# A change to a kernel

A Trainium2 kernel in raw Bass. Each change is traced through the code before it is run; then its result is given, and at the end why.

## The inputs

From the reference program:

~~~python
D_MODEL = 1024
BATCH = 1
SEQ = 256
DEPTH = 1
HEAD_DIM = 64
ROT_FRACTION = 4
ROPE_THETA = 500000.0
DSA_HEADS = D_MODEL // 2 // HEAD_DIM
DSA_KV_RANK = 128
IDX_HEADS = 8
IDX_DIM = 32
DSA_TOPK_MAX = 256
NSA_HEADS = D_MODEL // 2 // HEAD_DIM
NSA_KV_GROUPS = 2
CMP_LEN = 32
CMP_STRIDE = 16
CMP_HIDDEN = 256
SEL_BLOCK = 64
SEL_COUNT = 16
WINDOW = 512
N_GROUPS = 4
EXPERTS_PER_GROUP = 8
N_EXPERTS = N_GROUPS * EXPERTS_PER_GROUP
EXPERT_TOPK = 2
D_EXPERT = 256
Q_BLOCK = 128
NORM_EPS = 1e-6
NEG_INF = -1e30
TINY = 1e-30
IN_PROJ_COLS = (DSA_HEADS * HEAD_DIM + DSA_KV_RANK + IDX_HEADS * IDX_DIM + IDX_HEADS + IDX_DIM
                + NSA_HEADS * HEAD_DIM + 6 * NSA_KV_GROUPS * HEAD_DIM + 3 * NSA_HEADS + 2 * D_MODEL)
kernel_name = 'hybrid_dsa_nsa_hmoe_block'
~~~

The reference program's inputs, by name, type and shape:

~~~text
x: float32 [1, 256, 1024]
c: float32 [1, 1024]
positions: int32 [1, 256]
w_ada: float32 [1, 1024, 6144]
b_ada: float32 [1, 6144]
g_norm1: float32 [1, 1024]
w_in: float32 [1, 1024, 4288]
g_kv_latent: float32 [1, 128]
w_kv_up: float32 [1, 128, 1024]
pe_cmp_k: float32 [1, 32, 64]
pe_cmp_v: float32 [1, 32, 64]
w_cmp1_k: float32 [1, 2048, 256]
w_cmp2_k: float32 [1, 256, 64]
w_cmp1_v: float32 [1, 2048, 256]
w_cmp2_v: float32 [1, 256, 64]
w_up_a: float32 [1, 512, 1024]
w_up_b: float32 [1, 512, 1024]
w_out: float32 [1, 1024, 1024]
g_norm2: float32 [1, 1024]
w_router_group: float32 [1, 1024, 4]
b_router_group: float32 [1, 4]
w_router_expert: float32 [1, 1024, 32]
b_router_expert: float32 [1, 32]
w_expert_gate: float32 [1, 32, 1024, 256]
w_expert_up: float32 [1, 32, 1024, 256]
w_expert_down: float32 [1, 32, 256, 1024]
g_final: float32 [1024]
~~~

## The kernel

This version passes the check below. Parts that the changes do not touch are left out, as marked.

~~~python
from contextlib import ExitStack
import numpy as np
import concourse.bass as bass
from concourse import mybir
F32 = mybir.dt.float32
F32R = mybir.dt.float32r
I32 = mybir.dt.int32
ALU = mybir.AluOpType
ACT = mybir.ActivationFunctionType
AX = mybir.AxisListType.X
P = 128
D = 1024
S = 256
KD = D // P
M = S // P
# ... lines 16 to 27 left out
EXPERTS, EXPERT_GROUPS = 32, 4
PER_GROUP = EXPERTS // EXPERT_GROUPS
FF = 256
# ... lines 31 to 46 left out
CH = 256
WINC = [(c, min(c + CH, MG)) for c in range(0, MG, CH)]
RING = 7
HI_SLOTS = 2
SLOTS = 64
# ... lines 52 to 57 stand in the diff
    act, dve = "act", "dve"
    def score(kind, m):
        return [(f"S{kind}{m}_{n}", dve) for n in range(2 * (m + 1))]
    def turn(kind, m):
        return [(f"T{kind}{m}_{n}", act) for n in range(2 * (m + 1))]
    def mg(n):
        return [(f"mg{n}", act)]
# ... lines 65 to 67 left out
    o += mg(0) + [("kvT", dve)] + mg(1) + [(f"kvp{n}", act) for n in range(4)]
    o += [("iqT", act), ("ikT", act), ("cmpx", act), ("qbT0", act), ("qbT1", act), ("ksT", act), ("kwT", act)]
    o += mg(2) + [(f"il{n}", act) for n in range(8)]
    o += [("cmp1", dve)] + mg(3) + [("cmpT", dve), ("cmp2", dve), ("sc0", dve), ("sc1", dve)]
# ... lines 72 to 87 stand in the diff
    o = []
    for name, _ in ORDER:
        if name[:3] == "ada":
            o += [(name, "ada", 4 * int(name[3:]) + j) for j in range(4)]
# ... lines 92 to 97 left out
        elif name in ("up0", "up4"):
# ... lines 99 to 106 left out
def hi_buffer(kind, n):
    if kind == "win":
        return n % 3
    if kind == "mg":
        return n % 2
# ... lines 112 to 118 stand in the diff
                 w_expert_up, w_expert_down, g_final, out):
    base = (nc.sbuf_base + 63) // 64 * 64
# ... lines 121 to 124 left out
        def __call__(self, name, shape, dt=F32):
# ... lines 126 to 131 left out
        return nc.alloc_sbuf_tensor_at(name, shape, dt, offset=at)
# ... lines 133 to 135 left out
    ident = keep("ident", [P, P])
    ones = keep("ones", [P, P])
    tri = keep("tri", [P, P])
# ... lines 139 to 143 left out
    A2 = keep("A2", [P, KD])
# ... lines 145 to 147 left out
    tiny = keep("tiny", [P, 64])
# ... lines 149 to 151 left out
    x1 = keep("x1", [P, M, D])
# ... lines 153 to 192 left out
    rows = place("rows", [P, P], F32, pT_at[0] + 4096)
# ... lines 194 to 227 left out
    diag2 = e("diag2", [P, D])
    x1n = e("x1n", [P, M, D])
    x1hi = e("x1hi", [P, M, D], F32R)
# ... lines 231 to 239 stand in the diff
    sig = e("sig", [P, FF])
    act_rows = e("act_rows", [P, FF])
    aT = e("aT", [P, 2, 2 * SLOTS])
    yhi = e("yhi", [P, D], F32R)
    ylo = e("ylo", [P, D], F32R)
    route = e("route", [P, M, 36])
    r4 = e("r4", [P, 6, M, EXPERT_GROUPS])
# ... lines 247 to 253 stand in the diff
    most = e("most", [P, 1])
    mosti = e("mosti", [P, 1], I32)
    with ExitStack() as ctx:
        bank = [ctx.enter_context(nc.psum_tensor(f"bank{n}", [P, 512], F32)) for n in range(8)]
        def sem(name):
            return ctx.enter_context(nc.semaphore(name))
        x_in = sem("x_in")
        rows_in = sem("rows_in")
        more_rows_in = sem("more_rows_in")
        pos_in = sem("pos_in")
        kv_w_in = sem("kv_w_in")
        cmp_w_in = sem("cmp_w_in")
# ... lines 266 to 271 stand in the diff
        wlo_pool = sem("wlo_pool")
        wlo_dve = sem("wlo_dve")
# ... lines 274 to 291 left out
        rms_ready = sem("rms_ready")
# ... lines 293 to 318 left out
        mlanded = [sem(f"mlanded{n}") for n in range(MRING)]
        pick_ready = sem("pick_ready")
        xg_done = sem("xg_done")
        xgT_act = sem("xgT_act")
        xgT_dve = sem("xgT_dve")
        gu_done = sem("gu_done")
        tanh_g = sem("tanh_g")
        a_ready = sem("a_ready")
        turned = sem("turned")
        aT_ready = sem("aT_ready")
        put_done = sem("put_done")
        put_ready = sem("put_ready")
# ... lines 331 to 333 left out
        sc_done = sem("sc_done")
        sc_drained = sem("sc_drained")
# ... lines 336 to 341 stand in the diff
            return sum(1 for _, who in ORDER[:INDEX[name] + 1] if who == engine)
        def made(eng, name):
            eng.wait_ge(product_done, INDEX[name] + 1)
        def drained(eng, name):
            who = ORDER[INDEX[name]][1]
            eng.wait_ge({"act": act_drained, "dve": dve_drained, "late": late_drained}[who], drains_until(name, who))
# ... lines 348 to 352 left out
            def do(self, ins):
                ins.then_inc(self.s, 1)
                self.n += 1
            def settle(self):
                self.eng.wait_ge(self.s, self.n)
        def chunk(kind, n):
            return ring[:, CHUNK_AT[kind, n] % RING, :]
# ... lines 360 to 362 left out
        def split_part(kind, n):
            return whi[hi_buffer(kind, n)], ring_lo[:, CHUNK_AT[kind, n] % RING, :]
        def split_ready(eng, kind, n):
            mine = [c for c in SPLITS[:SPLITS.index((kind, n)) + 1] if by_pool(*c) == by_pool(kind, n)]
            eng.wait_ge(wlo_pool if by_pool(kind, n) else wlo_dve, len(mine))
        def user(kind, n):
            return CHUNKS[CHUNK_AT[kind, n]][0]
        def low_part(eng, kind, n):
            eng.wait_ge(whi_ready, SPLITS.index((kind, n)) + 1)
            hi, lo = split_part(kind, n)
            wd = WINC[n][1] - WINC[n][0] if kind == "win" else CH
# ... lines 374 to 376 left out
        def chunk_source(kind, n):
            if kind == "ada":
                return w_ada[:, n * CH:(n + 1) * CH].rearrange("(k p) n -> p k n", p=P)
            if kind == "win":
                lo, hi = WINC[n]
# ... lines 382 to 393 left out
        E = RING + HI_SLOTS
# ... lines 395 to 400 left out
        def gate_up_weights(j4, k):
            at = MSLOTS[PIECES * j4]
            t, at = (ring, at) if at < E else (extra, at - E)
            return t[:, at:at + 2, k * CH:(k + 1) * CH]
# ... lines 405 to 410 stand in the diff
                        made(sp, "Tdsa0_1")
                        sp.dma_start(xr[:, :, :], x[0].rearrange("(m p) d -> p m d", p=P)).then_inc(x_again, 16)
                    if (kind, n) == ("win", 2):
                        sp.dma_start(w_kv[:, :], w_kv_up[0]).then_inc(kv_w_in, 16)
                        for j, w in enumerate((w_cmp2_k, w_cmp2_v)):
                            sp.dma_start(w2[:, j, :, :], w[0].rearrange("(t p) d -> p t d", p=P)).then_inc(cmp_w_in, 16)
                        sp.dma_start(wr[:, :, 0:EXPERT_GROUPS], w_router_group[0].rearrange("(k p) n -> p k n", p=P)).then_inc(router_in, 16)
                        sp.dma_start(wr[:, :, EXPERT_GROUPS:], w_router_expert[0].rearrange("(k p) n -> p k n", p=P)).then_inc(router_in, 16)
                        sp.dma_start(brow[:, 0:EXPERT_GROUPS], b_router_group[0].partition_broadcast(P)).then_inc(router_in, 16)
                        sp.dma_start(brow[:, EXPERT_GROUPS:], b_router_expert[0].partition_broadcast(P)).then_inc(router_in, 16)
                    if at >= RING:
                        made(sp, CHUNKS[at - RING][0])
                    src = chunk_source(kind, n)
                    dst = chunk(kind, n)[:, 0:src.shape[1] * src.shape[2]]
                    sp.dma_start(dst.rearrange("p (k n) -> p k n", k=src.shape[1]), src).then_inc(landed[at % RING], 16)
                def piece(i, n):
                    q = n % PIECES
                    if q < 2:
                        w = w_expert_gate if q == 0 else w_expert_up
                        src = w[bass.ds(i, 1)].rearrange("o (k p) n -> p (o k) n", p=P)
                        dst = mslot(n).rearrange("p (k n) -> p k n", k=KD)
                    else:
                        src = w_expert_down[bass.ds(i, 1)].rearrange("o (k p) n -> p (o k) n", p=P)
# ... lines 434 to 446 left out
                def stream(r, first):
                    with sp.Fori(first, EXPERTS // 4) as it:
                        for b in range(2):
                            done = r * (EXPERTS // 2) + it * 2 + (b - 1)
                            sp.wait_ge(gu_done, done)
# ... lines 452 to 454 left out
                            sp.wait_ge(down_done, done)
# ... lines 456 to 458 left out
                sp.wait_ge(most_ready, 1)
                count = sp.value_load(mosti[0:1, 0:1], min_val=0, max_val=S)
                with sp.Fori(1, ROUNDS) as r:
                    with sp.If(count > r * SLOTS):
# ... lines 463 to 471 stand in the diff
                g.memset(ones[:, :], 1.0).then_inc(consts, 1)
                g.memset(tri[:, :], 1.0).then_inc(consts, 1)
# ... lines 474 to 491 left out
                for kind, n in SPLITS:
                    if kind == "upb" and n == 0:
                        g.wait_ge(o_hi, 1)
                        g.tensor_tensor(oblo[:, :, :], obT[:, :, :], obhi[:, :, :].bitcast(F32), ALU.subtract).then_inc(ob_lo, 1)
# ... lines 496 to 498 left out
                g.memset(acc[:, :, :], 0.0).then_inc(acc_zero, 1)
                g.wait_ge(x1n_ready, 1)
                g.wait_ge(hi_ready, 1)
                g.tensor_tensor(x1lo[:, :, :], x1n[:, :, :], x1hi[:, :, :].bitcast(F32), ALU.subtract).then_inc(lo_ready, 1)
            ALL_CONSTS = 8 + 5
            @block.scalar
            def _(act):
# ... lines 506 to 512 stand in the diff
                    act.wait_ge(recip_ms, n)
                    act.activation(t, t, ACT.Sqrt).then_inc(rms_ready, 1)
                drained(act, "rows")
                act.activation(condT[:, :], cols[:, R_C:R_C + KD], ACT.Tanh, scale=0.5).then_inc(tanh_c, 1)
                act.wait_ge(x_in, 16)
                for m in range(M):
# ... lines 519 to 523 left out
                    else:
                        step.do(ins)
# ... lines 526 to 532 stand in the diff
                        made(act, user(*before[-1]))
# ... lines 534 to 539 stand in the diff
                    name = f"xT{n}"
                    if n % 2:
                        made(act, name)
                        for kk in range(2):
                            k = 2 * n + kk
                            ins = act.activation(hT[:, k, :], bank_of(name)[:, kk * S:kk * S + S], ACT.Identity,
                                                 scale=A1[:, k:k + 1], bias=modT[:, k:k + 1])
# ... lines 547 to 554 stand in the diff
                    made(act, name)
                    act.activation(dst, src, ACT.Copy).then_inc(act_drained, 1)
                def win(n):
                    lo, hi = WINC[n]
                    w = hi - lo
                    copy_out(f"win{n}", xp[:, :, lo:hi], bank_of(f"win{n}")[:, 0:M * w].rearrange("p (m n) -> p m n", m=M))
                def mg(n):
                    made(act, f"mg{n}")
                    act.activation(gT[:, 2 * n:2 * n + 2, :], bank_of(f"mg{n}")[:, :].rearrange("p (t n) -> p t n", t=2),
                                   ACT.Tanh, scale=0.5).then_inc(act_drained, 1)
                    if n + 2 < KD:
                        high_part("mg", n + 2)
# ... lines 567 to 589 left out
                for n in range(4):
                    m, half = n // 2, n % 2
# ... lines 592 to 703 left out
                act.dma_start(gfbc[:, :], g_final.partition_broadcast(P)).then_inc(gf_in, 16)
                act.wait_ge(x1n_ready, 1)
                act.activation(x1hi[:, :, :], x1n[:, :, :], ACT.Copy).then_inc(hi_ready, 1)
                act.wait_ge(rt_shift, 1)
# ... lines 708 to 735 stand in the diff
                rounds(0)
# ... lines 737 to 749 stand in the diff
            def _(dve):
                step = Steps(dve, dve_step)
                do, settle = step.do, step.settle
# ... lines 753 to 760 left out
                drain_done(dve.tensor_copy(cols[:, :], bank_of("rows")[:, 0:R_END]))
# ... lines 762 to 766 left out
                dve.wait_ge(rms_ready, 1)
# ... lines 768 to 797 left out
                for n, row in enumerate((11, 10)):
                    src = trig[:, row, :].rearrange("p (m f) -> p m f", m=M)
# ... lines 800 to 803 left out
                def ada(n):
                    made(dve, f"ada{n}")
                    drain_done(dve.tensor_copy(adaR[n % 2][:, :], bank_of(f"ada{n}")[:, 0:CH]))
                def adt(n):
                    made(dve, f"adt{n}")
                    drain_done(dve.tensor_tensor(modT[:, 8 * n:8 * n + 8].rearrange("p (q c) -> p c q", c=2),
                                                 bank_of(f"adt{n}")[:, 0:2 * P].rearrange("p (c q) -> p c q", c=2)[:, :, 0:P:32],
                                                 cols[:, R_BADA + 8 * n:R_BADA + 8 * n + 8].rearrange("p (q c) -> p c q", c=2), ALU.add))
                def hT_low(n):
                    dve.wait_ge(h_hi, 1 + HT_ORDER.index(n))
                    s = slice(2 * n, 2 * n + 2)
                    dve.tensor_tensor(hTlo[:, s, :], hT[:, s, :], hThi[:, s, :].bitcast(F32), ALU.subtract).then_inc(h_lo, 1)
# ... lines 816 to 822 left out
                dve.memset(tiny[:, 60:61], 0.0).then_inc(mod1_ready, 1)
                for n in (0, 2):
                    name = f"xT{n}"
                    made(dve, name)
                    for kk in range(2):
                        k = 2 * n + kk
# ... lines 829 to 837 stand in the diff
                    cosv = table[:, 0].unsqueeze(2).to_broadcast([P, M, heads, rot])
# ... lines 839 to 873 left out
                for n in range(2):
                    pe = cols[:, (R_PEK, R_PEV)[n]:(R_PEK, R_PEV)[n] + CMP_TILES]
                    for gi in range(GROUPS):
                        src = cx[:, n, gi, :]
# ... lines 878 to 947 left out
                def scores(u):
# ... lines 949 to 965 left out
                def normalise(u):
                    kind, m = UNITS[u]
                    nk = P * (m + 1)
                    p, so = probs[u % 2], 4 * (u % 2)
                    dve.wait_ge(unit_exp, u + 1)
                    do(dve.reciprocal(stats[:, so + 3, :], stats[:, so + 2, :]))
                    settle()
                    if kind != "dsa":
                        branch = 1 if kind == "sel" else 2
                        for par in range(2):
                            s = stats[:, so + 3, par * PAIRS:(par + 1) * PAIRS]
                            do(dve.tensor_tensor(s, s, gates[:, m, 3 * par + branch:3 * HEADS:6], ALU.mult))
                        settle()
                    dve.tensor_tensor(p[:, :, 0:nk], p[:, :, 0:nk], stats[:, so + 3, :].unsqueeze(2).to_broadcast([P, HEADS, nk]),
                                      ALU.mult).then_inc(unit_probs, 1)
                index_scores()
                scores(0)
                scores(1)
                normalise(0)
                normalise(1)
                scores(2)
# ... lines 987 to 1005 stand in the diff
                for k in range(KD):
                    ins = dve.tensor_scalar(diag[:, k * P:(k + 1) * P], ident[:, :], modT[:, 16 + k:17 + k], 0.5, ALU.mult, ALU.mult)
                ins.then_inc(diag_ready, 1)
                drained(dve, "adt5")
# ... lines 1010 to 1015 left out
                dve.tensor_reduce(wshs[:, :], wsh[:, :, :].rearrange("p k n -> p n k"), AX, ALU.add).then_inc(shift_ready, 1)
                low_part(dve, "upa", 0)
                dve.wait_ge(o_hi, 2)
                dve.tensor_tensor(oalo[:, :, :], oaT[:, :, :], oahi[:, :, :].bitcast(F32), ALU.subtract).then_inc(oa_lo, 1)
                low_part(dve, "upa", 1)
                def merged_low(t):
                    dve.wait_ge(mT_hi, t + 1)
                    dve.tensor_tensor(mTlo[:, t, :], mT[:, t, :], mThi[:, t, :].bitcast(F32), ALU.subtract).then_inc(gates_ready, 1)
# ... lines 1024 to 1127 left out
                drain_done(dve.scalar_tensor_tensor(slot[:, :, 0:EXPERTS], bank_of("pos")[:, 0:2 * EXPERTS].rearrange("p (m n) -> p m n", m=M),
                                                    1.0, sel[:, :, 0:EXPERTS], ALU.add, ALU.mult))
                dve.tensor_copy(mosti[:, :], most[:, :]).then_inc(most_ready, 1)
                drained(dve, "pos")
                do(dve.tensor_scalar_add(slot[:, :, 0:EXPERTS], slot[:, :, 0:EXPERTS], -1.0))
# ... lines 1133 to 1149 stand in the diff
                    for n in range(4):
                        dve.wait_ge(sc_done, 4 * s + n + 1)
                        av = acc[:, n // 2, (n % 2) * 512:(n % 2) * 512 + 512]
# ... lines 1153 to 1188 stand in the diff
                    dve.wait_ge(sc_drained, 4 * last + 4)
                    scatter_out(last)
                picks(0, 0)
                dve.memset(aT[:, :, :], 0.0).then_inc(aT_ready, 1)
                dve.memset(yw[1][:, :], 0.0).then_inc(put_ready, 1)
                dve.memset(putT[1][:, :].bitcast(F32), 0.0).then_inc(sc_drained, 4)
                dve.wait_ge(sc_drained, 4)
                dve.wait_ge(acc_zero, 1)
                dve.wait_ge(aT_ready, 1)
                dve.wait_ge(put_ready, 1)
                dve.wait_ge(most_ready, 1)
                count = dve.value_load(mosti[0:1, 0:1], min_val=0, max_val=S)
# ... lines 1201 to 1207 left out
                for m in range(M):
                    do(dve.tensor_tensor(acc[:, m, :], acc[:, m, :], gt2bc[:, :], ALU.mult))
# ... lines 1210 to 1219 stand in the diff
                    n = INDEX[name]
                    if n >= 8:
                        drained(pe, ORDER[n - 8][0])
# ... lines 1223 to 1230 stand in the diff
                def ada(n, apart=False):
                    b = begin(f"ada{n}")
                    steps = [(q, k) for q in range(4) for k in range(KD)] if apart else [(q, k) for k in range(KD) for q in range(4)]
                    for q, k in steps:
                        if k == 0:
                            arrived(pe, "ada", 4 * n + q)
                        w = chunk("ada", 4 * n + q).rearrange("p (k n) -> p k n", k=KD)
                        ins = pe.matmul(b[32 * q:32 * q + 32, 0:CH], condB[:, k, :], w[:, k, :], start=(k == 0),
                                        stop=(k == KD - 1), tile_position=(0, 32 * q))
                    done(ins)
                def adt(n):
                    b = begin(f"adt{n}")
                    drained(pe, f"ada{n}")
                    for t in range(2):
                        ins = pe.transpose(b[:, t * P:(t + 1) * P], adaR[n % 2][:, t * P:(t + 1) * P], ident[:, :])
                    done(ins)
# ... lines 1247 to 1261 left out
                    return ins
                def win(n):
# ... lines 1264 to 1274 stand in the diff
                def mg(n):
                    b = begin(f"mg{n}")
                    split_ready(pe, "mg", n)
                    w = [v.rearrange("p (k n) -> p k n", k=KD) for v in split_part("mg", n)]
                    for t in range(2):
                        ins = cross(b[:, t * S:(t + 1) * S], lambda k: [v[:, k, t * P:(t + 1) * P] for v in w],
                                    lambda k: [v[:, k, :] for v in (hThi, hTlo)])
                    done(ins)
# ... lines 1283 to 1307 left out
                for n in range(4):
                    m, half = n // 2, n % 2
# ... lines 1310 to 1377 left out
                def scores(u):
                    kind, m = UNITS[u]
                    nk = P * (m + 1)
                    per = PAIRS // (m + 1)
                    for blk in range(m + 1):
                        banks = [begin(f"S{kind}{m}_{2 * blk + par}") for par in range(2)]
                        for j in range(per):
                            for par in range(2):
                                i = blk * per + j
                                g = (2 * i + par) // (HEADS // GROUPS)
                                r = slice(par * HD, (par + 1) * HD)
                                q = (qaT if kind == "dsa" else qbT)[r, i, m * P:(m + 1) * P]
                                k = kaT[r, i, 0:nk] if kind == "dsa" else (ksT if kind == "sel" else kwT)[r, g, 0:nk]
                                ins = pe.matmul(banks[par][:, j * nk:(j + 1) * nk], q, k, start=True, stop=True, tile_position=(par * HD, 0))
                                if j == per - 1:
                                    done(ins)
# ... lines 1394 to 1450 left out
                scores(2)
                mg(5)
# ... lines 1453 to 1475 stand in the diff
                pe.wait_ge(diag_ready, 1)
                for n in range(2):
                    b = begin(f"gb{n}")
                    done(pe.matmul(b[:, :], ones[:, :], diag[:, n * 512:n * 512 + 512], start=True, stop=True))
# ... lines 1480 to 1521 left out
                    router(m, range(6))
# ... lines 1523 to 1553 stand in the diff
                    for j in range(2):
                        pe.wait_ge(mlanded[PIECES * (2 * b + j) + 2], 16 * (its + 1))
                    for n in range(2):
                        for t in range(2):
                            for j in range(2):
                                w = mslot(PIECES * (2 * b + j) + 2).rearrange("p (k n) -> p k n", k=2)
                                ins = pe.matmul(bank[4 + n][j * SLOTS:(j + 1) * SLOTS, :], aT[:, t, j * SLOTS:(j + 1) * SLOTS],
                                                w[:, t, n * 512:n * 512 + 512], start=(t == 0), stop=(t == 1))
                    ins.then_inc(down_done, 1)
                def scatter(s, b, m):
                    pe.wait_ge(ylo_ready, s + 1)
                    for half in range(2):
                        n = 2 * m + half
                        pe.wait_ge(sc_drained, 4 * s + 3 + n)
                        for q, y in enumerate((yhi, ylo)):
                            ins = pe.matmul(bank[6 + n % 2][:, :], putT[b][:, m * P:(m + 1) * P],
# ... lines 1570 to 1604 stand in the diff
                pe.wait_ge(most_ready, 1)
                count = pe.value_load(mosti[0:1, 0:1], min_val=0, max_val=S)
# ... lines 1607 to 1633 left out
~~~

## The check

Each version is built for the chip and then run in the instruction-level simulator with its race detector on. The run must end, and the outputs must be finite and agree with the reference within bounds. A version can fail by a data race, a semaphore race, a deadlock, NaN or inf, wrong values, a read of memory that it has not written, or a refusal by the build. The simulator fills memory that was never written with NaN and refuses most reads of bytes that still belong to an earlier tile.

## Change 1, to the kernel above

~~~diff
--- before.py
+++ after.py
@@ -52,6 +52,7 @@
 ROUNDS = S // SLOTS
 MRING = 12
 PIECES = 3
+QUADS = EXPERTS // 4
 R_C, R_BADA, R_G1, R_G2, R_GKV, R_PEK, R_PEV, R_END = 0, 8, 56, 64, 72, 73, 89, 105
 UNITS = [("sel", 0), ("win", 0), ("sel", 1), ("win", 1), ("dsa", 0), ("dsa", 1)]
 def product_order():
@@ -72,16 +73,16 @@
     o += score("sel", 0) + score("win", 0) + mg(4)
     o += [(f"pcT{n}", act) for n in range(4)]
     o += [("qaT0", act), ("qaT1", act), ("kaT0", act), ("kaT1", act)]
-    o += turn("sel", 0) + score("sel", 1) + mg(5) + turn("win", 0) + score("win", 1) + mg(6) + mg(7)
-    o += [("PVb0", act)] + turn("sel", 1) + score("dsa", 0) + [("ada2", dve)] + turn("win", 1) + [("PVb1", act)]
-    o += score("dsa", 1) + [("adt2", dve), ("ada3", dve)] + turn("dsa", 0) + [("adt3", dve), ("PVa0", act), ("ada4", dve)]
-    o += [("ada5", dve), ("adt4", dve)] + turn("dsa", 1) + [("adt5", dve), ("PVa1", act), ("gb0", act), ("gb1", act)]
+    o += turn("sel", 0) + score("sel", 1) + mg(5) + turn("win", 0) + score("win", 1) + mg(6) + [("ada2", dve)] + mg(7)
+    o += [("adt2", dve), ("PVb0", act)] + turn("sel", 1) + score("dsa", 0) + [("ada3", dve)] + turn("win", 1)
+    o += [("PVb1", act), ("adt3", dve)] + score("dsa", 1) + [("ada4", dve)] + turn("dsa", 0) + [("adt4", dve), ("PVa0", act)]
+    o += [("ada5", dve)] + turn("dsa", 1) + [("adt5", dve), ("PVa1", act), ("gb0", act), ("gb1", act)]
     o += [("up0", dve), ("up1", dve), ("rsh", dve)] + [(f"up{n}", dve) for n in range(2, KD)]
     o += [("out0", dve), ("gb2", act), ("out1", dve), ("gb3", act), ("x1T0", act), ("out2", dve), ("x1T1", act)]
     o += [("out3", dve), ("x1T2", act), ("x1T3", act), ("rt0", dve), ("rt1", dve), ("pos", dve)]
     return o
-H_LO_ORDER = [0, 2, 1, 3]
-HT_ORDER = [1, 0, 3, 2]
+H_LO_ORDER = [0, 1, 2, 3]
+HT_ORDER = [1, 0, 2, 3]
 ORDER = product_order()
 INDEX = {name: n for n, (name, _) in enumerate(ORDER)}
 def chunk_order():
@@ -112,7 +113,7 @@
     return {("upa", 0): 0, ("upb", 0): 1, ("upa", 1): 3, ("upb", 1): 4, ("out", 0): 0, ("out", 1): 1,
             ("out", 2): 5, ("out", 3): 6}[kind, n]
 def by_pool(kind, n):
-    return kind != "upa"
+    return kind != "upa" and (kind, n) != ("win", 0)
 def layer_kernel(nc, x, c, positions, w_ada, b_ada, g_norm1, w_in, g_kv_latent, w_kv_up, pe_cmp_k,
                  pe_cmp_v, w_cmp1_k, w_cmp2_k, w_cmp1_v, w_cmp2_v, w_up_a, w_up_b, w_out, g_norm2,
                  w_router_group, b_router_group, w_router_expert, b_router_expert, w_expert_gate,
@@ -231,9 +232,9 @@
     x1lo = e("x1lo", [P, M, D], F32R)
     acc = e("acc", [P, M, D])
     gfbc = e("gfbc", [P, D])
-    xgT = [e(f"xgT{n}", [P, KD, 2 * SLOTS]) for n in range(2)]
-    pick = [e(f"pick{n}", [P, M, 2 * SLOTS], F32R) for n in range(2)]
-    pickw = [e(f"pickw{n}", [P, M, 2 * SLOTS]) for n in range(2)]
+    xgT = [e(f"xgT{n}", [P, KD, 4 * SLOTS]) for n in range(2)]
+    pick = [e(f"pick{n}", [P, M, 4 * SLOTS], F32R) for n in range(2)]
+    pickw = [e(f"pickw{n}", [P, M, 4 * SLOTS]) for n in range(2)]
     putT = [e(f"putT{n}", [P, M * P], F32R) for n in range(2)]
     yw = [e(f"yw{n}", [P, 1]) for n in range(2)]
     thg = e("thg", [P, FF])
@@ -247,7 +248,7 @@
     r8 = e("r8", [P, 12, M, PER_GROUP])
     r32 = e("r32", [P, M, EXPERT_GROUPS, PER_GROUP])
     r1 = e("r1", [P, 20, M])
-    NCOL = EXPERTS + 2
+    NCOL = EXPERTS + 4
     comb = e("comb", [P, M, NCOL])
     sel = e("sel", [P, M, NCOL])
     slot = e("slot", [P, M, NCOL])
@@ -266,6 +267,8 @@
         router_in = sem("router_in")
         x_again = sem("x_again")
         mod1_ready = sem("mod1_ready")
+        first_hi = sem("first_hi")
+        first_lo = sem("first_lo")
         h_hi = sem("h_hi")
         h_lo = sem("h_lo")
         whi_ready = sem("whi_ready")
@@ -336,6 +339,8 @@
         silu_step = sem("silu_step")
         mo_step = sem("mo_step")
         result = sem("result")
+        scaled = sem("scaled")
+        half_done = sem("half_done")
         stored = sem("stored")
         NCONST = 9
         def drains_until(name, engine):
@@ -405,6 +410,9 @@
         with nc.Block() as block:
             @block.sync
             def _(sp):
+                for lo, src in ((R_G1, g_norm1.rearrange("a (k p) -> (a k) p", p=P)),
+                                (R_G2, g_norm2.rearrange("a (k p) -> (a k) p", p=P))):
+                    sp.dma_start(rows[lo:lo + src.shape[0], :], src).then_inc(rows_in, 16)
                 sp.dma_start(xs[:, :, :], x[0].rearrange("(m p) d -> p m d", p=P)).then_inc(x_in, 16)
                 for at, (_, kind, n) in enumerate(CHUNKS):
                     if kind == "upa" and n == 0:
@@ -463,9 +471,7 @@
                         stream(r, 0)
             @block.gpsimd
             def _(g):
-                for lo, src in ((R_G2, g_norm2.rearrange("a (k p) -> (a k) p", p=P)),
-                                (R_GKV, g_kv_latent),
-                                (R_PEK, pe_cmp_k[0].rearrange("(j e) d -> j (e d)", e=2)),
+                for lo, src in ((R_PEK, pe_cmp_k[0].rearrange("(j e) d -> j (e d)", e=2)),
                                 (R_PEV, pe_cmp_v[0].rearrange("(j e) d -> j (e d)", e=2))):
                     g.dma_start(rows[lo:lo + src.shape[0], :], src).then_inc(more_rows_in, 16)
                 g.memset(ident[:, :], 0.0).then_inc(consts, 1)
@@ -506,7 +512,7 @@
                 step = Steps(act, act_step)
                 for lo, src in ((R_C, c.rearrange("a (k p) -> (a k) p", p=P)),
                                 (R_BADA, b_ada.rearrange("a (k p) -> (a k) p", p=P)),
-                                (R_G1, g_norm1.rearrange("a (k p) -> (a k) p", p=P))):
+                                (R_GKV, g_kv_latent)):
                     act.dma_start(rows[lo:lo + src.shape[0], :], src).then_inc(rows_in, 16)
                 act.dma_start(posi[:, :], positions[0].rearrange("(m p) -> p m", p=P), allow_slow_non_contiguous=True).then_inc(pos_in, 16)
                 def root(n, t):
@@ -526,7 +532,7 @@
                 root(1, tiny[:, 0:M])
                 act.wait_ge(angles, 1)
                 act.activation(trig[:, 10:12, :], trig[:, 8:10, :], ACT.Sin).then_inc(trig_ready, 1)
-                def high_part(kind, n):
+                def high_part(kind, n, halves=False):
                     at = SPLITS.index((kind, n))
                     before = [c for c in SPLITS[:at] if hi_buffer(*c) == hi_buffer(kind, n)]
                     if before:
@@ -534,6 +540,9 @@
                     arrived(act, kind, n)
                     wd = WINC[n][1] - WINC[n][0] if kind == "win" else CH
                     w = slice(0, KD * wd)
+                    if halves:
+                        half, w = slice(0, KD * wd // 2), slice(KD * wd // 2, KD * wd)
+                        act.activation(split_part(kind, n)[0][:, half], chunk(kind, n)[:, half], ACT.Copy).then_inc(first_hi, 1)
                     act.activation(split_part(kind, n)[0][:, w], chunk(kind, n)[:, w], ACT.Copy).then_inc(whi_ready, 1)
                 act.wait_ge(mod1_ready, 1)
                 for n in HT_ORDER:
@@ -547,8 +556,7 @@
                         ins.then_inc(act_drained, 1)
                     drained(act, name)
                     act.activation(hThi[:, 2 * n:2 * n + 2, :], hT[:, 2 * n:2 * n + 2, :], ACT.Copy).then_inc(h_hi, 1)
-                    if n == 1:
-                        high_part("win", 0)
+                high_part("win", 0, halves=True)
                 for n in (1, 2):
                     high_part("win", n)
                 def copy_out(name, dst, src):
@@ -708,28 +716,31 @@
                 act.activation(r4[:, 1, :, :], r4[:, 0, :, :], ACT.Exp).then_inc(rt_exp, 1)
                 act.wait_ge(rt_shift, 2)
                 act.activation(r1[:, 6, :], r1[:, 5, :], ACT.Exp).then_inc(rt_exp, 1)
-                def xg_out(count, buf):
-                    act.wait_ge(xg_done, 2 * count + 1)
-                    for k in range(4):
-                        ins = act.activation(xgT[buf][:, k, :], bank[0][:, k * P:k * P + P], ACT.Identity,
+                def xg_out(g, buf, pb):
+                    act.wait_ge(xg_done, 4 * g + 2 * pb + 1)
+                    for j in range(2):
+                        k = 4 * pb + j
+                        ins = act.activation(xgT[buf][:, k, :], bank[0][:, j * 256:(j + 1) * 256], ACT.Identity,
                                              scale=A2[:, k:k + 1], bias=modT[:, 24 + k:25 + k])
                     ins.then_inc(xgT_act, 1)
                 def rounds(r, late=False):
                     if late:
                         act.wait_ge(gu_done, r * (EXPERTS // 2))
-                    xg_out(r * (EXPERTS // 2 + 1), 0)
-                    with act.Fori(0, EXPERTS // 4) as it:
-                        for b in range(2):
-                            pair = r * (EXPERTS // 2) + it * 2 + b
+                    for pb in range(2):
+                        xg_out(r * (QUADS + 1), 0, pb)
+                    with act.Fori(0, QUADS // 2) as it:
+                        for b in range(4):
+                            pair = r * (EXPERTS // 2) + it * 4 + b
+                            q, pb = b // 2, b % 2
                             act.wait_ge(gu_done, pair + 1)
                             act.wait_ge(aT_ready, pair + 1)
-                            act.activation(thg[:, :], bank[2 + b][:, 0:FF], ACT.Tanh, scale=0.5).then_inc(tanh_g, 1)
-                            xg_out(pair + r + 1, 1 - b)
+                            act.activation(thg[:, :], bank[2 + pb][:, 0:FF], ACT.Tanh, scale=0.5).then_inc(tanh_g, 1)
+                            xg_out(r * (QUADS + 1) + it * 2 + q + 1, 1 - q, pb)
                             act.wait_ge(down_done, pair + 1)
                             act.wait_ge(put_ready, pair + 2)
                             act.wait_ge(sc_drained, 4 * (pair + r) + 8)
                             for n in range(2):
-                                ins = act.activation(yhi[:, n * 512:n * 512 + 512], bank[4 + n][:, :], ACT.Copy, scale=yw[b][:, 0:1])
+                                ins = act.activation(yhi[:, n * 512:n * 512 + 512], bank[4 + n][:, :], ACT.Copy, scale=yw[pb][:, 0:1])
                             ins.then_inc(yhi_ready, 1)
                 act.wait_ge(most_ready, 1)
                 count = act.value_load(mosti[0:1, 0:1], min_val=0, max_val=S)
@@ -737,13 +748,20 @@
                 with act.Fori(1, ROUNDS) as r:
                     with act.If(count > r * SLOTS):
                         rounds(r, late=True)
+                step.do(act.activation(tiny[:, 17:18], ident[:, 0:1], ACT.Sqrt))
                 for m in range(M):
                     act.wait_ge(result, m + 1)
                     ins = act.activation(x1n[:, m, :], acc[:, m, :], ACT.Square, accum_out=tiny[:, 6 + m:7 + m])
                     ins.then_inc(squares, 1)
                 root(4, tiny[:, 6:6 + M])
+                act.wait_ge(scaled, 2)
+                act.wait_ge(rms_ready, 4)
+                act.activation(x1[:, 1, :], x1[:, 1, :], ACT.Copy, scale=tiny[:, 7:8]).then_inc(half_done, 1)
                 for m in range(M):
-                    act.wait_ge(result, M + m + 1)
+                    if m:
+                        act.wait_ge(half_done, 1)
+                    else:
+                        act.wait_ge(result, M + 1)
                     act.dma_start(out[0, m * P:(m + 1) * P, :], x1[:, m, :]).then_inc(stored, 16)
                 act.wait_ge(stored, 16 * M)
             @block.vector
@@ -829,9 +847,14 @@
                         ins = dve.tensor_scalar(hT[:, k, :], bank_of(name)[:, kk * S:kk * S + S], A1[:, k:k + 1],
                                                 modT[:, k:k + 1], ALU.mult, ALU.add)
                     ins.then_inc(late_drained, 1)
+                for n in H_LO_ORDER:
                     hT_low(n)
-                for n in (1, 3):
-                    hT_low(n)
+                dve.wait_ge(first_hi, 1)
+                hi, lo = split_part("win", 0)
+                half, rest = slice(0, KD * CH // 2), slice(KD * CH // 2, KD * CH)
+                dve.tensor_tensor(lo[:, half], chunk("win", 0)[:, half], hi[:, half].bitcast(F32), ALU.subtract).then_inc(first_lo, 1)
+                dve.wait_ge(whi_ready, 1)
+                dve.tensor_tensor(lo[:, rest], chunk("win", 0)[:, rest], hi[:, rest].bitcast(F32), ALU.subtract).then_inc(wlo_dve, 1)
                 def rotate(xv, heads, table, rot, final=None):
                     half = rot // 2
                     av, bv = ropeA[:, :, 0:heads, 0:rot], ropeB[:, :, 0:heads, 0:rot]
@@ -987,19 +1010,19 @@
                 select(0)
                 scores(3)
                 normalise(2)
+                ada(2)
                 select(1)
+                adt(2)
                 scores(4)
                 normalise(3)
-                ada(2)
-                scores(5)
-                adt(2)
-                normalise(4)
                 ada(3)
                 adt(3)
+                scores(5)
+                normalise(4)
+                ada(4)
+                adt(4)
                 normalise(5)
-                ada(4)
                 ada(5)
-                adt(4)
                 adt(5)
                 made(dve, "PVa0")
                 drained(dve, "adt2")
@@ -1133,17 +1156,18 @@
                 settle()
                 def picks(first, buf):
                     for m in range(M):
-                        for j in range(2):
+                        for j in range(4):
                             s = slice(j * SLOTS, (j + 1) * SLOTS)
                             sc = slot[:, m, bass.ds(first + j, 1)]
                             w = comb[:, m, bass.ds(first + j, 1)]
                             dve.tensor_scalar(pick[buf][:, m, s], iota_slot[:, :], sc, None, ALU.is_equal)
                             ins = dve.tensor_scalar(pickw[buf][:, m, s], iota_slot[:, :], sc, w, ALU.is_equal, ALU.mult)
                     ins.then_inc(pick_ready, 1)
-                def xg_out(count, buf):
-                    dve.wait_ge(xg_done, 2 * count + 2)
-                    for k in range(4, KD):
-                        ins = dve.tensor_scalar(xgT[buf][:, k, :], bank[1][:, (k - 4) * P:(k - 3) * P], A2[:, k:k + 1],
+                def xg_out(g, buf, pb):
+                    dve.wait_ge(xg_done, 4 * g + 2 * pb + 2)
+                    for j in range(2):
+                        k = 4 * pb + 2 + j
+                        ins = dve.tensor_scalar(xgT[buf][:, k, :], bank[1][:, j * 256:(j + 1) * 256], A2[:, k:k + 1],
                                                 modT[:, 24 + k:25 + k], ALU.mult, ALU.add)
                     ins.then_inc(xgT_dve, 1)
                 def scatter_out(s):
@@ -1153,36 +1177,39 @@
                         dve.tensor_tensor(av, bank[6 + n % 2][:, :], av, ALU.add).then_inc(sc_drained, 1)
                 def rounds(r, late=False):
                     if late:
-                        dve.wait_ge(pick_ready, r * (EXPERTS // 2 + 1))
+                        dve.wait_ge(pick_ready, r * (QUADS + 1))
                         dve.tensor_scalar_add(slot[:, :, :], slot[:, :, :], float(-SLOTS)).then_inc(mo_step, 1)
                         dve.wait_ge(mo_step, r)
-                        dve.wait_ge(xg_done, r * (EXPERTS + 2))
+                        dve.wait_ge(xg_done, 4 * r * (QUADS + 1))
                         dve.wait_ge(put_done, r * (EXPERTS // 2))
                         zero_rows()
                         picks(0, 0)
-                    xg_out(r * (EXPERTS // 2 + 1), 0)
-                    with dve.Fori(0, EXPERTS // 4) as it:
-                        for b in range(2):
-                            pair = r * (EXPERTS // 2) + it * 2 + b
-                            picks(it * 4 + 2 * b + 2, 1 - b)
+                    for pb in range(2):
+                        xg_out(r * (QUADS + 1), 0, pb)
+                    with dve.Fori(0, QUADS // 2) as it:
+                        for b in range(4):
+                            pair = r * (EXPERTS // 2) + it * 4 + b
+                            q, pb = b // 2, b % 2
+                            if pb == 0:
+                                picks(it * 8 + 4 * q + 4, 1 - q)
                             dve.wait_ge(tanh_g, pair + 1)
-                            dve.scalar_tensor_tensor(sig[:, :], thg[:, :], 1.0, bank[2 + b][:, 0:FF], ALU.add, ALU.mult).then_inc(silu_step, 1)
+                            dve.scalar_tensor_tensor(sig[:, :], thg[:, :], 1.0, bank[2 + pb][:, 0:FF], ALU.add, ALU.mult).then_inc(silu_step, 1)
                             dve.wait_ge(silu_step, pair + 1)
-                            dve.tensor_tensor(act_rows[:, :], bank[2 + b][:, FF:2 * FF], sig[:, :], ALU.mult).then_inc(a_ready, 1)
+                            dve.tensor_tensor(act_rows[:, :], bank[2 + pb][:, FF:2 * FF], sig[:, :], ALU.mult).then_inc(a_ready, 1)
                             dve.wait_ge(put_done, pair + 1)
-                            pb = bank[3 - b]
-                            dve.tensor_copy(putT[b][:, :], pb[:, 0:M * P])
-                            dve.tensor_copy(yw[b][:, :], pb[:, M * P:M * P + 1]).then_inc(put_ready, 1)
+                            other = bank[3 - pb]
+                            dve.tensor_copy(putT[pb][:, :], other[:, 0:M * P])
+                            dve.tensor_copy(yw[pb][:, :], other[:, M * P:M * P + 1]).then_inc(put_ready, 1)
                             dve.wait_ge(sc_drained, 4 * (pair + r) + 4)
                             scatter_out(pair + r)
                             dve.wait_ge(turned, pair + 1)
-                            dve.tensor_copy(aT[:, :, :], bank[2 + b][:, 0:FF].rearrange("p (t n) -> p t n", t=2)).then_inc(aT_ready, 1)
-                            xg_out(pair + r + 1, 1 - b)
+                            dve.tensor_copy(aT[:, :, :], bank[2 + pb][:, 0:FF].rearrange("p (t n) -> p t n", t=2)).then_inc(aT_ready, 1)
+                            xg_out(r * (QUADS + 1) + it * 2 + q + 1, 1 - q, pb)
                             dve.wait_ge(put_ready, pair + 2)
                             dve.wait_ge(yhi_ready, pair + 1)
                             for n in range(2):
                                 s = slice(n * 512, n * 512 + 512)
-                                ins = dve.scalar_tensor_tensor(ylo[:, s], bank[4 + n][:, :], yw[b][:, 0:1], yhi[:, s].bitcast(F32),
+                                ins = dve.scalar_tensor_tensor(ylo[:, s], bank[4 + n][:, :], yw[pb][:, 0:1], yhi[:, s].bitcast(F32),
                                                                ALU.mult, ALU.subtract)
                             ins.then_inc(ylo_ready, 1)
                     last = (r + 1) * (EXPERTS // 2) + r
@@ -1210,10 +1237,12 @@
                     settle()
                     dve.tensor_tensor(acc[:, m, :], acc[:, m, :], x1[:, m, :], ALU.add).then_inc(result, 1)
                 dve.wait_ge(result, M)
+                for m in range(M):
+                    dve.tensor_tensor(x1[:, m, :], acc[:, m, :], gfbc[:, :], ALU.mult).then_inc(scaled, 1)
                 mean_square(3 + M, tiny[:, 6:6 + M], D)
                 dve.wait_ge(rms_ready, 4)
-                for m in range(M):
-                    dve.scalar_tensor_tensor(x1[:, m, :], acc[:, m, :], tiny[:, 6 + m:7 + m], gfbc[:, :], ALU.mult, ALU.mult).then_inc(result, 1)
+                dve.wait_ge(scaled, 1)
+                dve.tensor_scalar(x1[:, 0, :], x1[:, 0, :], tiny[:, 6:7], None, ALU.mult).then_inc(result, 1)
             @block.tensor
             def _(pe):
                 def begin(name):
@@ -1223,8 +1252,8 @@
                     return bank_of(name)
                 def done(ins):
                     ins.then_inc(product_done, 1)
-                pe.wait_ge(rows_in, 16 * 3)
-                pe.wait_ge(more_rows_in, 16 * 4)
+                pe.wait_ge(rows_in, 16 * 5)
+                pe.wait_ge(more_rows_in, 16 * 2)
                 pe.wait_ge(consts, ALL_CONSTS)
                 b = begin("rows")
                 done(pe.transpose(b[:, 0:R_END], rows[0:R_END, :], ident[0:R_END, 0:R_END]))
@@ -1264,11 +1293,16 @@
                     lo, hi = WINC[n]
                     wd = hi - lo
                     b = begin(f"win{n}")
-                    split_ready(pe, "win", n)
+                    if n > 0:
+                        split_ready(pe, "win", n)
                     w = [v[:, 0:KD * wd].rearrange("p (k n) -> p k n", k=KD) for v in split_part("win", n)]
                     for m in range(M):
                         def tile_ready(k):
                             pe.wait_ge(h_lo, H_LO_ORDER.index(k // 2) + 1)
+                            if k == 0:
+                                pe.wait_ge(first_lo, 1)
+                            elif k == KD // 2:
+                                split_ready(pe, "win", 0)
                         ins = cross(b[:, m * wd:(m + 1) * wd], lambda k: [v[:, k, m * P:(m + 1) * P] for v in (hThi, hTlo)],
                                     lambda k: [v[:, k, :] for v in w], tile_ready if n + m == 0 else None)
                     done(ins)
@@ -1453,23 +1487,23 @@
                 turns(1)
                 scores(3)
                 mg(6)
+                ada(2)
                 mg(7)
+                adt(2)
                 pv_b(0)
                 turns(2)
                 drained(pe, "kaT1")
                 scores(4)
-                ada(2)
+                ada(3)
                 turns(3)
                 pv_b(1)
+                adt(3)
                 scores(5)
-                adt(2)
-                ada(3)
+                ada(4)
                 turns(4)
-                adt(3)
+                adt(4)
                 pv_a(0)
-                ada(4)
                 ada(5)
-                adt(4)
                 turns(5)
                 adt(5)
                 pv_a(1)
@@ -1523,31 +1557,35 @@
                 drained(pe, "x1T3")
                 for m in range(M):
                     done(router(m, range(6, KD)))
+                def stay_warm(times):
+                    for _ in range(times):
+                        pe.matmul(bank[7][:, :], ident[:, :], diag2[:, 0:512], start=True, stop=True)
+                stay_warm(7)
                 pe.wait_ge(sel_ready, 1)
                 b = begin("pos")
                 E = EXPERTS
-                pe.matmul(b[:, 0:E], tri[:, :], sel[:, 0, 0:E], start=True, stop=True)
-                pe.matmul(b[:, E:2 * E], tri[:, :], sel[:, 1, 0:E], start=True, stop=False)
+                pe.matmul(b[:, 0:2 * E].rearrange("p (m n) -> p m n", m=M), tri[:, :], sel[:, :, 0:E], start=True, stop=False)
                 pe.matmul(b[:, E:2 * E], ones[:, :], sel[:, 0, 0:E], start=False, stop=True)
                 pe.matmul(b[:, 2 * E:3 * E], ones[:, :], sel[:, 0, 0:E], start=True, stop=False)
                 done(pe.matmul(b[:, 2 * E:3 * E], ones[:, :], sel[:, 1, 0:E], start=False, stop=True))
-                def gather(count, buf, half, first=False):
-                    pe.wait_ge(pick_ready, count + 1)
-                    if not first:
-                        pe.wait_ge((xgT_act, xgT_dve)[half], count)
-                    for k in range(4):
-                        kk = 4 * half + k
+                def gather(g, buf, step, first=False):
+                    half = step % 2
+                    pe.wait_ge(pick_ready, g + 1)
+                    if not (first and step < 2):
+                        pe.wait_ge((xgT_act, xgT_dve)[half], 2 * g + step // 2)
+                    for j in range(2):
+                        k = 2 * step + j
                         for n, (src, m) in enumerate(((s, m) for s in (x1hi, x1lo) for m in range(M))):
-                            ins = pe.matmul(bank[half][:, k * P:(k + 1) * P], src[:, m, kk * P:(kk + 1) * P],
+                            ins = pe.matmul(bank[half][:, j * 256:(j + 1) * 256], src[:, m, k * P:(k + 1) * P],
                                             pick[buf][:, m, :], start=(n == 0), stop=(n == 3))
                     ins.then_inc(xg_done, 1)
-                def gate_up(its, b):
+                def gate_up(its, q, b):
                     for j in range(2):
                         for q in range(2):
                             pe.wait_ge(mlanded[PIECES * (2 * b + j) + q], 16 * (its + 1))
                     for k in range(KD):
                         for j in range(2):
-                            ins = pe.matmul(bank[2 + b][j * SLOTS:(j + 1) * SLOTS, :], xgT[b][:, k, j * SLOTS:(j + 1) * SLOTS],
+                            ins = pe.matmul(bank[2 + b][j * SLOTS:(j + 1) * SLOTS, :], xgT[q][:, k, (2 * b + j) * SLOTS:(2 * b + j + 1) * SLOTS],
                                             gate_up_weights(2 * b + j, k), start=(k == 0), stop=(k == KD - 1))
                     ins.then_inc(gu_done, 1)
                 def down(its, b):
@@ -1570,35 +1608,39 @@
                                             y[:, half * 512:half * 512 + 512], start=(q == 0), stop=(q == 1))
                         ins.then_inc(sc_done, 1)
                 def rounds(r, late=False):
-                    for half in range(2):
-                        gather(r * (EXPERTS // 2 + 1), 0, half, first=not late)
-                    with pe.Fori(0, EXPERTS // 4) as it:
-                        its = r * (EXPERTS // 4) + it
-                        for b in range(2):
-                            pair = r * (EXPERTS // 2) + it * 2 + b
-                            pe.wait_ge(xgT_act, pair + r + 1)
-                            pe.wait_ge(xgT_dve, pair + r + 1)
+                    for step in range(4):
+                        gather(r * (QUADS + 1), 0, step, first=not late)
+                    with pe.Fori(0, QUADS // 2) as it:
+                        for b in range(4):
+                            q, pb = b // 2, b % 2
+                            pair = r * (EXPERTS // 2) + it * 4 + b
+                            g = r * (QUADS + 1) + it * 2 + q
+                            its = r * QUADS + it * 2 + q
+                            pe.wait_ge(xgT_act, 2 * g + 2)
+                            pe.wait_ge(xgT_dve, 2 * g + 2)
                             pe.wait_ge(put_ready, pair + 1)
-                            gate_up(its, b)
+                            gate_up(its, q, pb)
                             pe.wait_ge(aT_ready, pair + 1)
-                            pb = bank[3 - b]
+                            other = bank[3 - pb]
+                            half = slice(pb * P, (pb + 1) * P)
                             for m in range(M):
-                                pe.transpose(pb[:, m * P:(m + 1) * P], pick[b][:, m, :].bitcast(F32), ident[:, :])
+                                pe.transpose(other[:, m * P:(m + 1) * P], pick[q][:, m, half].bitcast(F32), ident[:, :])
                             for m in range(M):
-                                ins = pe.matmul(pb[:, M * P:M * P + 1], pickw[b][:, m, :], ones[:, 0:1], start=(m == 0), stop=(m == M - 1))
+                                ins = pe.matmul(other[:, M * P:M * P + 1], pickw[q][:, m, half], ones[:, 0:1], start=(m == 0), stop=(m == M - 1))
                             ins.then_inc(put_done, 1)
-                            scatter(pair + r, 1 - b, 0)
-                            gather(pair + r + 1, 1 - b, 0)
-                            scatter(pair + r, 1 - b, 1)
+                            scatter(pair + r, 1 - pb, 0)
+                            gather(g + 1, 1 - q, 2 * pb)
+                            scatter(pair + r, 1 - pb, 1)
                             pe.wait_ge(a_ready, pair + 1)
                             for t in range(2):
-                                ins = pe.transpose(bank[2 + b][:, t * P:(t + 1) * P], act_rows[:, t * P:(t + 1) * P], ident[:, :])
+                                ins = pe.transpose(bank[2 + pb][:, t * P:(t + 1) * P], act_rows[:, t * P:(t + 1) * P], ident[:, :])
                             ins.then_inc(turned, 1)
-                            gather(pair + r + 1, 1 - b, 1)
+                            gather(g + 1, 1 - q, 2 * pb + 1)
                             pe.wait_ge(aT_ready, pair + 2)
-                            down(its, b)
+                            down(its, pb)
                     for m in range(M):
                         scatter((r + 1) * (EXPERTS // 2) + r, 1, m)
+                stay_warm(3)
                 drained(pe, "pos")
                 pe.wait_ge(hi_ready, 1)
                 pe.wait_ge(lo_ready, 1)
~~~

### Trace

1. Hunks in order.
 - QUADS = 8.
 - ORDER moves ada2..ada5 and adt2..adt4. H_LO_ORDER and HT_ORDER change.
 - by_pool excludes ("win", 0).
 - xgT, pick and pickw double their columns. NCOL = 36.
 - New semaphores: first_hi, first_lo, scaled, half_done.
 - The row DMAs move among SP, Pool and Activation.
 - high_part gains halves.
 - Activation xg_out and rounds, and the final norm, are rewritten.
 - DVE hT_low order, win 0 low part, ada/adt order, picks, xg_out, rounds and tail change.
 - PE: waits on rows, win tile_ready, ada order, stay_warm on bank 7, the pos matmul, and gather, gate_up and rounds by quads.

2. Row loads. SP issues 2 increments of 16 on rows_in and Activation issues 3, so the total is 80. PE waits `rows_in, 16 * 5`. Pool keeps two DMAs, and PE waits `more_rows_in, 16 * 2`. Only the full total is waited on, so no partial count can mislead. Destination rows 0, 8, 56, 64, 72, 73 and 89 remain covered once each.

3. Does win 0 reach PE complete? Activation writes hi columns 0:1024 (first_hi), then 1024:2048 (whi_ready 1). DVE waits each, writes the matching lo half, and raises first_lo and then wlo_dve. PE waits first_lo at k=0 and `split_ready(pe, "win", 0)` at k=4, which is wlo_dve >= 1. Column 1024 is k=4 at width 256, so the boundary agrees. Later upa waits count win 0 in `mine`, because by_pool is false for both. That DVE raises wlo_dve once per low_part sits in left-out lines.

4. Can the hT order lock up? DVE drains xT0 and xT2 first, then runs hT_low 0,1,2,3, which wait for h_hi 2,1,3,4. Activation goes 1,0,2,3, and its waits on late_drained need only the DVE drains already ahead. PE waits h_lo k//2+1, which matches. No cycle.

5. ada order. The DVE-drained products in ORDER run Swin1, ada2, adt2, Sdsa0, ada3, adt3, Sdsa1, ada4, adt4, ada5, adt5. DVE calls scores(3), ada2, adt2, scores(4), ada3, adt3, scores(5), ada4, adt4, ada5, adt5: the same. PE calls match ORDER too. adaR[0] is rewritten by ada4 only after DVE passed adt2. With mg5 at ring position p, mg7 sits at p+6 and needs position p-1 released, which is earlier than mg5. PE's adt2 now waits on DVE's ada2, behind normalise(2) and unit_exp 3; where Activation issues that exp is left out, so this stays open.

6. Gather and xg_out counts. For quad g, steps 0..3 fill k=0,1 (bank 0), 2,3 (bank 1), 4,5 (bank 0) and 6,7 (bank 1). Activation waits 4g+2pb+1 and takes 4pb+j; DVE waits 4g+2pb+2 and takes 4pb+2+j. Before a bank is reused, gather waits xgT_act or xgT_dve >= 2g+step//2. First trip g=0: steps 0 and 1 do not wait, steps 2 and 3 wait for 1. Within a bank, j=1's start clears bits only after j=0's group has finished. The counts hold, and in round 0 they end at g+1 = 8.

7. Picks. They run at pb==0 and fill pick[1-q]. The last reader is the previous quad's second pair, whose put_done DVE waited for on its preceding trip. The last call has first = 24+4+4 = 32, columns 32..35 of 36. How those columns are initialised is left out.

8. Does gate_up read the right xgT? The call is `gate_up(its, q, pb)` and the definition is `def gate_up(its, q, b):`. Its body begins
 `for j in range(2):` / `for q in range(2):` / `pe.wait_ge(mlanded[PIECES * (2 * b + j) + q], ...)`.
 The inner loop rebinds the parameter q. After the two loops q is 1 whatever was passed. The following matmul uses `xgT[q][:, k, ...]`, so it always names xgT[1]. In the version before, gate_up had no parameter q and used xgT[b], so the loop name was harmless there.

9. First trip, it=0, b=0, q=0, pb=0, round 0. Both xg_out calls before the loop wrote xgT[0]: `xg_out(r * (QUADS + 1), 0, pb)`. PE waits xgT_act >= 2 and xgT_dve >= 2, which cover xgT[0] only. gate_up then reads xgT[1] columns 0:128, which no printed line has written. The bytes hold either the fill or what an earlier buffer left at that address; the allocator lines are left out, so which of the two cannot be told.

10. Second trip, b=1, q=0, pb=1. During pair 0, Activation and DVE run xg_out(1, 1, 0): Activation writes xgT[1] k=0,1 and DVE writes k=2,3. DVE's write waits xg_done >= 6, raised by PE's gather(1, 1, 1). PE then waits aT_ready >= 2, which DVE raises before that xg_out, runs down, and reaches pair 1's gate_up with waits xgT_act >= 2, xgT_dve >= 2 and put_ready >= 2.
 Is any of these raised after the DVE write? The xgT_dve value 2 comes from the prologue, and this write would make it 3. put_ready 2 is pair 0's putT copy, which precedes it in DVE program order. The mlanded waits concern weights.

11. So PE reads xgT[1][:, 2:4, 128:256] while DVE may be writing those bytes, and nothing orders the two. For Activation, the write of k=0,1 is likewise announced by xgT_act 3, while PE waits for 2. It follows tanh_g, which does gate a_ready, but the write itself comes after that increment. gather step 2, which would wait for 3, is issued only after pair 1's gate_up. The Trainium skill's overview page says engines are independent and need a semaphore between them; here there is none. This race is present on every schedule, since it is a missing edge and not a timing.

12. A middle case, q=1 (b=2,3): xgT[1] is the intended buffer and 2g+2 covers it. Every q=0 quad misreads. Wrong activations would follow for half the experts if nothing else stopped the run.

13. Remaining places.
 - PE `other` holds 256 transposed columns plus one column in a 512-column bank: fits.
 - Tail: DVE writes x1 halves as acc times gfbc and raises scaled. Activation waits scaled 2 and rms_ready 4 before scaling half 1 in place. DVE scales half 0 after scaled 1 and rms_ready 4. The stores wait result M+1 and half_done 1. Closed, apart from gf_in's wait, which is unseen.
 - pos: the merged matmul starts columns 0:64, the ones product adds to 32:64, and the later start touches only finished columns. Sound by the PSUM page of the Trainium skill, where a start clears bits and not data.
 - stay_warm writes bank 7 without begin. Which product owned that bank depends on ORDER entries left out.
 - SBUF: xgT grows 8 KiB, pick and pickw 2 KiB each. The total cannot be formed.

14. Weighing. The shadowed q in gate_up is certain. Pair 0 reads a buffer not yet filled, which could surface as NaN or stale data depending on what lay there. At pair 1, xgT[1] is read while xg_out writes it, with no wait between, and the race detector should report that independent of values. The forecast is a data race on xgT[1], with NaN or an unwritten read the nearest alternative.

Verdict before the run: it fails with a data race (chance of passing: 3 in 100).

### Result

The version read memory that it had not written, or went out of bounds.

~~~text
RuntimeError: Attempt to read data for sbuf tensor xgT1_149 (id: 106) accessed memory that's potentially conflicting with
  - x1sq_121 (line 133, 
~~~

## Trying a fix

Steps 8 and 9 found it: the inner loop rebinds `q`, so pair 0 reads unwritten `xgT[1]`. The message, cut after "line 133, ", names xgT1_149 (id 106) as read and x1sq_121 as the other tensor at those bytes. The loop needs its own name.

~~~diff
--- before.py
+++ after.py
@@ -1582,6 +1582,6 @@
                 def gate_up(its, q, b):
                     for j in range(2):
-                        for q in range(2):
-                            pe.wait_ge(mlanded[PIECES * (2 * b + j) + q], 16 * (its + 1))
+                        for part in range(2):
+                            pe.wait_ge(mlanded[PIECES * (2 * b + j) + part], 16 * (its + 1))
                     for k in range(KD):
                         for j in range(2):
~~~

With the loop index named `part`, `xgT[q]` keeps the caller's buffer, and the waits for `2 * g + 2` cover all four writes of it. The two piece waits are unchanged, and no semaphore or space is added. What could remain hidden lies in left-out lines: the setup of columns 32 to 35, and the wait on gf_in ahead of the rewritten tail. Those risks are smaller than the evidence that the counts close. Chance of passing: 85 in 100.

The patched version passed the check.

The pass confirms that the rebound name brought about the refused read. Renaming it cures the fault: `xgT[q]` follows the caller, and no wait is added, no overlap given up and no part of the change taken back. The single run does not prove the other hunks one by one, such as `stay_warm` on bank 7, and the patched version was not run on a chip.

## Why change 1 failed

The rule that decides comes from the check as printed: most reads of bytes that still belong to an earlier tile are refused. The wrong buffer comes from the code. Before the change, `xgT[b]` took its index from a parameter that no loop rebound. A chip would be harmed: half the quads would multiply the wrong buffer, the first pair with leftover bytes (not run).

The trace in hindsight. Steps 8 and 9 reached the cause; step 14 ranked it wrongly. Step 14 put the race of pair 1 first, calling NaN or an unwritten read "the nearest alternative". It treated the unknown previous owner of the bytes as leaving the outcome open. The check as printed fails both fates: never-written memory is NaN, and bytes of an earlier tile are refused. Pair 0's read precedes pair 1's in PE program order, so with an earlier buffer at that address the refused read came before any pair 1 race.

Step 11's missing wait follows from the same line. It goes with the repair, since in the patched version pair 1 reads `xgT[0]`, covered by the waits of 2. Step 11's "present on every schedule" was no ground for ranking it above an earlier certain read.

Step 5's "position p-1 released" follows from ORDER, the four chunks per ada and `RING = 7` if each mg takes one chunk; the line that places the mg chunks is left out, so it was not fully shown.

To carry over. When a change adds a parameter to a function, check that no loop inside rebinds that name before its use. If the wrong buffer results, look at the first trip: most reads before that buffer's first write are refused there if the bytes still belong to an earlier buffer, before a race on a later trip can be met.
